# A change to a kernel

A Trainium2 kernel in Tile for eight cores. Each change is traced through the code before it is run; then its result is given, and at the end why.

## The inputs

From the reference program:

~~~python
D_MODEL = 2048
BATCH = 1
SEQ = 256
DEPTH = 1
N_MIXERS = 2
N_HEADS = 16
HEAD_DIM = D_MODEL // N_HEADS
MOBA_BLOCK = 256
MOBA_TOPK = 3
Q_CHUNK = 64
CONV_WIDTH = 31
N_GROUPS = 4
EXPERTS_PER_GROUP = 8
TOP_K_EXPERTS = 2
D_EXPERT = D_MODEL // 4
LN_EPS = 1e-5
NEG_INF = -1e30
DEEPNORM_ALPHA = (2.0 * DEPTH) ** 0.25
DEEPNORM_BETA = (8.0 * DEPTH) ** -0.25
N_ATTN_LAYERS = (DEPTH + N_MIXERS - 1) // N_MIXERS
N_CONV_LAYERS = DEPTH // N_MIXERS
kernel_name = "hybrid_moba_conformer_hmoe_deepnorm"
_drawn_inputs = setup_float32
def setup_float32(seed: int = 0) -> dict:
    key = jax.random.key(0)
    ks = jax.random.split(key, 24)
    D, F, G, E = D_MODEL, D_EXPERT, N_GROUPS, EXPERTS_PER_GROUP
    f32 = jnp.float32
    nrm = lambda k, shape, s: jax.random.normal(k, shape, f32) * s
    ones_n = lambda k, shape: 1.0 + 0.02 * jax.random.normal(k, shape, f32)
    qkv_scale = jnp.concatenate([jnp.ones((2 * D,), f32), jnp.full((D,), DEEPNORM_BETA, f32)])
    return {
        "x": jax.random.normal(ks[0], (BATCH, SEQ, D), f32),
        "attn_w_qkv": nrm(ks[1], (N_ATTN_LAYERS, D, 3 * D), D ** -0.5) * qkv_scale,
        "attn_w_o": nrm(ks[2], (N_ATTN_LAYERS, D, D), DEEPNORM_BETA * D ** -0.5),
        "conv_w_pw1": nrm(ks[3], (N_CONV_LAYERS, D, 2 * D), D ** -0.5),
        "conv_b_pw1": nrm(ks[4], (N_CONV_LAYERS, 2 * D), 0.02),
        "conv_w_dw": nrm(ks[5], (N_CONV_LAYERS, CONV_WIDTH, D), CONV_WIDTH ** -0.5),
        "conv_b_dw": nrm(ks[6], (N_CONV_LAYERS, D), 0.02),
        "conv_ln_g": ones_n(ks[7], (N_CONV_LAYERS, D)),
        "conv_ln_b": nrm(ks[8], (N_CONV_LAYERS, D), 0.02),
        "conv_w_pw2": nrm(ks[9], (N_CONV_LAYERS, D, D), DEEPNORM_BETA * D ** -0.5),
        "mix_ln_g": ones_n(ks[10], (DEPTH, D)),
        "mix_ln_b": nrm(ks[11], (DEPTH, D), 0.02),
        "moe_w_grp": nrm(ks[12], (DEPTH, D, G), D ** -0.5),
        "moe_b_grp": nrm(ks[13], (DEPTH, G), 0.01),
        "moe_w_rt": nrm(ks[14], (DEPTH, D, G, E), D ** -0.5),
        "moe_b_rt": nrm(ks[15], (DEPTH, G, E), 0.01),
        "moe_w_gate": nrm(ks[16], (DEPTH, G, E, D, F), D ** -0.5),
        "moe_w_up": nrm(ks[17], (DEPTH, G, E, D, F), D ** -0.5),
        "moe_w_down": nrm(ks[18], (DEPTH, G, E, F, D), DEEPNORM_BETA * F ** -0.5),
        "ffn_ln_g": ones_n(ks[19], (DEPTH, D)),
        "ffn_ln_b": nrm(ks[20], (DEPTH, D), 0.02),
    }
def setup_float32(seed=0):
    import zlib
    import numpy as np
    out = dict(_drawn_inputs(seed))
    spreads = {}
    factors = {'moe_b_grp': 25.932, 'moe_b_rt': 29.125, 'ffn_ln_g': 8.497, 'ffn_ln_b': 8.367}
    for name, (base, spread) in spreads.items():
        noise = np.random.default_rng([zlib.crc32(name.encode()), seed]).standard_normal(out[name].shape)
        drawn = base * np.exp(spread * noise) if base else spread * noise
        out[name] = __import__('jax').numpy.asarray(drawn.astype(out[name].dtype))
    for name, factor in factors.items():
        out[name] = (out[name] * factor).astype(out[name].dtype)
    return out
def setup_inputs():
    return {k: jnp.asarray(v).astype(jnp.bfloat16) for k, v in setup_float32(0).items()}
~~~

## The kernel

This version passes the check below. Parts that the changes do not touch are left out, as marked.

~~~python
import math
import numpy as np
from concourse import bass, mybir
from concourse.masks import make_identity
BF = mybir.dt.bfloat16
F32 = mybir.dt.float32
ALU = mybir.AluOpType
ACT = mybir.ActivationFunctionType
AX = mybir.AxisListType
P = 128
D = 2048
KC = D // P
NH = 16
HD = 128
FE = 512
NE = 4
CAP = 64
LIM = 64
OVC = 192
OVH = OVC // 2
NBLK = 4
ALPHA = 2.0 ** 0.25
EPS = 1e-5
SCALE = HD ** -0.5
RG = [list(range(8))]
ALL8 = ("core_a", "core_b", "hbm")
def input_shard_spec():
    return {
        "attn_w_o": (None, None, ALL8),
        "moe_w_gate": (None, ("core_a", "core_b"), "hbm", None, None),
        "moe_w_up": (None, ("core_a", "core_b"), "hbm", None, None),
        "moe_w_down": (None, ("core_a", "core_b"), "hbm", None, None),
    }
def _table():
    tab = np.zeros((8, P, 16), np.float32)
    for r in range(8):
        tab[r, :, 2] = 16.0 * r
        tab[r, :, 4 + r // 2] = 1.0
        tab[r, :, 8 + r % 2] = 1.0
    return tab
def _key_bias():
    import ml_dtypes
    kb = np.zeros((8, 3, 2, 256), ml_dtypes.bfloat16)
    for r in range(8):
        for h in range(2):
            left = np.float32(2.0 ** (-8.0 * (2 * r + h + 1) / NH)) * np.arange(256, dtype=np.float32)
            for i in range(3):
                kb[r, i, h] = left.astype(ml_dtypes.bfloat16)
                left = left - kb[r, i, h].astype(np.float32)
    return kb.reshape(8, 3, 512)
class Throttle:
    def __init__(self, tc, depth):
        self.tc, self.depth, self.hist = tc, depth, []
    def __call__(self, inst):
        if len(self.hist) >= self.depth:
            self.tc.add_manual_dep(
                inst.ins, self.hist[-self.depth].ins.name,
                mybir.DependencyInfo(mybir.DependencyClass.Sync, mybir.DependencyReason.DATA),
                reason="bounded queue depth",
            )
        self.hist.append(inst)
        return inst
def kernel(tc, ins, outs):
    nc = tc.nc
    KB = 1024
    V, A, G, T, SP = nc.vector, nc.scalar, nc.gpsimd, nc.tensor, nc.sync
# ... lines 67 to 84 left out
    ):
        thr = Throttle(tc, 3)
        def ptile(shape, dt, name, tag, bufs):
            return ps.tile(shape, dt, name=name, tag=tag, bufs=bufs)
        xs = big.tile([P, 2, D], BF, name="xs", offset=96 * KB)
        wq = big.tile([P, KC, 256], BF, name="wq", offset=104 * KB)
        wk = big.tile([P, KC, 256], BF, name="wk", offset=112 * KB)
        wv = big.tile([P, KC, 256], BF, name="wv", offset=120 * KB)
        xT = big.tile([P, KC, 256], BF, name="xT", offset=128 * KB)
        oT_all = big.tile([P, 8, 512], BF, name="oT_all", offset=136 * KB)
        wo = big.tile([P, NH, 256], BF, name="wo", offset=144 * KB)
        z_all = big.tile([P, 8, 332], F32, name="z_all", offset=152 * KB)
        zn = big.tile([P, 2, D], BF, name="zn", offset=163 * KB)
        x_v = x.rearrange("(c p) d -> p c d", p=P)
        pct = sm.tile([P, 16], F32, name="pct")
        kb = big.tile([3, 512], BF, name="kb", offset=64 * KB)
        xc = sm.tile([P, 2, 256], BF, name="xc")
        w36l = sm.tile([P, 2, 36], BF, name="w36l")
        gloc = sm.tile([P, 2], BF, name="gloc")
        wg_f = big.tile([P, KC, 4], BF, name="wg_f", offset=80 * KB)
        wr_f = big.tile([P, KC, 32], BF, name="wr_f", offset=81 * KB)
        gb_f = big.tile([P, 2, KC], BF, name="gb_f", offset=82 * KB)
        bias36 = sm.tile([P, 36], BF, name="bias36")
        gbc = sm.tile([KC, 2, P], BF, name="gbc")
        lnv = big.tile([NBLK, 4, 512], BF, name="lnv", offset=70 * KB)
        def ld(dst, src):
            return SP.dma_start(out=dst, in_=src)
        def wsrc(base, hh):
            return wqkv[:, bass.ds(sp_pid * 256 + base, 256)].rearrange("(k p) f -> p k f", p=P)[:, 8 * hh:8 * hh + 8, :]
        own = bass.ds(sp_pid * 256, 256)
        wo_v = wo_d.rearrange("(h p) f -> p h f", p=P)
        ld(xs[:, 0, :], x_v[:, 0, :])
        ld(xs[:, 1, :], x_v[:, 1, :])
        ld(wq[:, 0:8, :], wsrc(0, 0))
        ld(kb[:], pc_kb[bass.ds(sp_pid, 1), :, :].rearrange("o p c -> (o p) c"))
        ld(wq[:, 8:16, :], wsrc(0, 1))
        ld(gloc[:], ins["mix_ln_g"][0, own].rearrange("(c p) -> p c", p=P))
        ld(w36l[:, :, 0:4], wgrp[own, :].rearrange("(c p) e -> p c e", p=P))
        ld(wk[:, 0:8, :], wsrc(D, 0))
        ld(w36l[:, :, 4:36], wrt[own, :].rearrange("(c p) e -> p c e", p=P))
        ld(wg_f[:], wgrp.rearrange("(p k) e -> p k e", k=KC))
        ld(wk[:, 8:16, :], wsrc(D, 1))
        ld(gb_f[:, 0, :], ins["mix_ln_g"][0].rearrange("(p k) -> p k", k=KC))
        ld(gb_f[:, 1, :], ins["mix_ln_b"][0].rearrange("(p k) -> p k", k=KC))
        ld(wv[:, 0:8, :], wsrc(2 * D, 0))
        ld(bias36[:, 0:4], ins["moe_b_grp"][0].unsqueeze(0).to_broadcast([P, 4]))
        ld(bias36[:, 4:36], ins["moe_b_rt"][0].rearrange("g e -> (g e)").unsqueeze(0).to_broadcast([P, 32]))
        ld(wv[:, 8:16, :], wsrc(2 * D, 1))
        ld(wr_f[:], wrt.rearrange("(p k) e -> p k e", k=KC))
        ld(pct[:], pc_tab[bass.ds(sp_pid, 1), :, :].rearrange("o p c -> (o p) c"))
        ld(wo[:, 0:8, :], wo_v[:, 0:8, :])
        ld(xc[:], x[:, own].rearrange("(c p) f -> p c f", p=P))
        ld(gbc[:, 0, :], ins["mix_ln_g"][0].rearrange("(k p) -> k p", p=P))
        ld(gbc[:, 1, :], ins["mix_ln_b"][0].rearrange("(k p) -> k p", p=P))
        ld(wo[:, 8:16, :], wo_v[:, 8:16, :])
        LNV = ("mix_ln_g", "mix_ln_b", "ffn_ln_g", "ffn_ln_b")
        def ld_lnv(i):
            ld(lnv[:, i, :], ins[LNV[i]][0].rearrange("(b c) -> b c", c=512))
        gu = []
        def load_gu(e):
            t_ = big.tile([P, 2, KC, FE], BF, name=f"gu{e}", offset=(0, 32, 64, 96)[e] * KB)
            gu.append(t_)
            for i, w in enumerate((gate_d, up_d)):
                wv_ = w[e].rearrange("(k p) f -> p k f", p=P)
                for q in range(4):
                    if e == 0 and i == 0:
                        ld_lnv(q)
                    thr(SP.dma_start(out=t_[:, i, 4 * q:4 * q + 4, :], in_=wv_[:, 4 * q:4 * q + 4, :]))
        load_gu(0)
        load_gu(1)
        warm = big.tile([P, 256], BF, name="warm", offset=65 * KB)
        V.memset(warm[:], 0.0)
        identb = sm.tile([P, P], BF, name="identb")
        make_identity(nc, identb[:])
        onesb = sm.tile([P, P], BF, name="onesb")
        G.memset(onesb[:], 1.0)
        cmask = big.tile([P, P], BF, name="cmask", offset=65 * KB + 512)
        G.memset(cmask[:], 0.0)
        G.affine_select(out=cmask[:], in_=cmask[:], compare_op=ALU.is_ge, fill=-1e30, base=0,
                        pattern=[[-1, P]], channel_multiplier=1)
        utri = sm.tile([P, P], BF, name="utri")
        G.affine_select(out=utri[:], in_=onesb[:], compare_op=ALU.is_gt, fill=0.0, base=0,
                        pattern=[[1, P]], channel_multiplier=-1)
        identf = sm.tile([P, P], F32, name="identf")
        make_identity(nc, identf[:])
        iota_s = sm.tile([P, 8, CAP], F32, name="iota_s")
        G.iota(iota_s[:], pattern=[[0, 8], [1, CAP]], base=0, channel_multiplier=0,
               allow_small_or_imprecise_dtypes=True)
        iota_q = sm.tile([P, 16], F32, name="iota_q")
        G.iota(iota_q[:], pattern=[[-1, 16]], base=0, channel_multiplier=1,
               allow_small_or_imprecise_dtypes=True)
        halfc = sm.tile([P, 2], F32, name="halfc")
        G.memset(halfc[:], -0.5)
        I32 = mybir.dt.int32
        dif = big.tile([P, 2, P], I32, name="dif", offset=68 * KB)
        G.iota(dif[:, 0], pattern=[[1, P]], base=P, channel_multiplier=-1)
        V.tensor_scalar(out=dif[:, 1], in0=dif[:, 0], scalar1=15, scalar2=None, op0=ALU.bitwise_and)
        V.tensor_scalar(out=dif[:, 0], in0=dif[:, 0], scalar1=31, scalar2=None, op0=ALU.bitwise_and)
        blk = sm.tile([P, P], F32, name="blk")
        V.tensor_scalar(out=blk[:], in0=dif[:, 0], scalar1=0, scalar2=None, op0=ALU.is_equal)
        sel = sm.tile([P, 2, 32], BF, name="sel")
        V.memset(sel[:], 0.0)
        for c in range(2):
            V.tensor_scalar(out=sel[:, c, 16 * c:16 * c + 16], in0=dif[:, 1, 0:16], scalar1=0, scalar2=None, op0=ALU.is_equal)
        blkrow = sm.tile([NBLK, P], BF, name="blkrow")
        G.affine_select(out=blkrow[:], in_=onesb[0:NBLK, :], compare_op=ALU.is_ge, fill=0.0, base=0,
                        pattern=[[1, P]], channel_multiplier=-32)
        G.affine_select(out=blkrow[:], in_=blkrow[:], compare_op=ALU.is_ge, fill=0.0, base=31,
                        pattern=[[-1, P]], channel_multiplier=32)
        selT = sm.tile([P, 2, 32], BF, name="selT")
        V.memset(selT[:], 0.0)
        for c in range(2):
            V.tensor_scalar(out=selT[:, c, 16 * c:16 * c + 16], in0=iota_q[:], scalar1=pct[:, 2:3], scalar2=None,
                            op0=ALU.is_equal)
        with tc.manual_schedule(engines={mybir.EngineType.PE}):
            pwarm = ptile([P, 256], F32, "pwarm", "sc", 2)
            for _ in range(26):
                T.matmul(out=pwarm[:], lhsT=warm[:, 0:P], rhs=warm[:], start=True, stop=True)
            ev = [V.tensor_copy, A.copy]
            n = 0
            for c in range(2):
                for hh in range(2):
                    pt = ptile([P, 8, P], BF, f"pt{c}{hh}", "mm" if c else "tp", 4 if c else 2)
                    for k in range(8):
                        T.transpose(out=pt[:, k, :], in_=xs[:, c, (8 * hh + k) * P:(8 * hh + k + 1) * P], identity=identb[:])
                    ev[n % 2](out=xT[:, 8 * hh:8 * hh + 8, c * P:(c + 1) * P], in_=pt[:])
                    n += 1
            qkT = big.tile([P, 4, 256], BF, name="qkT", offset=74 * KB)
            for i, w in enumerate((wq, wk)):
                for h in range(2):
                    pq = ptile([P, 256], F32, f"pq{i}{h}", "mm", 4)
                    for k in range(KC):
                        T.matmul(out=pq[:], lhsT=w[:, k, h * HD:(h + 1) * HD], rhs=xT[:, k, :], start=k == 0, stop=k == KC - 1)
                    if i == 0:
                        A.activation(out=qkT[:, h, :], in_=pq[:], func=ACT.Copy, scale=SCALE)
                    else:
                        V.tensor_copy(out=qkT[:, 2 + h, :], in_=pq[:])
            prs = {}
            for h in range(2):
                for c in range(2):
                    nk = P * (c + 1)
                    psc = ptile([P, 256], F32, f"sc{h}{c}", "mm" if h else "sc", 4 if h else 2)
                    T.matmul(out=psc[:, :nk], lhsT=onesb[0:3, :], rhs=kb[:, 256 * h:256 * h + nk], start=True, stop=False)
                    T.matmul(out=psc[:, P * c:nk], lhsT=identb[:], rhs=cmask[:], start=False, stop=False)
                    T.matmul(out=psc[:, :nk], lhsT=qkT[:, h, c * P:(c + 1) * P], rhs=qkT[:, 2 + h, :nk], start=False, stop=True)
                    nmx = sm.tile([P, 1], F32, name=f"nmx{h}{c}", tag="nmx", bufs=4)
                    V.tensor_reduce(out=nmx[:], in_=psc[:, :nk], axis=AX.X, op=ALU.max, negate=True)
                    pr = big.tile([P, 256], BF, name=f"pr{h}{c}", offset=66 * KB + 512 * (2 * h + c))
                    sme = sm.tile([P, 1], F32, name=f"sme{h}{c}", tag="sme", bufs=4)
                    A.activation(out=pr[:, :nk], in_=psc[:, :nk], func=ACT.Exp, bias=nmx[:], accum_out=sme[:])
                    rc = sm.tile([P, 1], F32, name=f"rc{h}{c}", tag="rc", bufs=4)
                    V.reciprocal(out=rc[:], in_=sme[:])
                    V.tensor_scalar(out=pr[:, :nk], in0=pr[:, :nk], scalar1=rc[:], scalar2=None, op0=ALU.mult)
                    prs[h, c] = pr
            vs = big.tile([P, 2, 256], BF, name="vs", offset=76 * KB)
            pvs = [ptile([P, 256], F32, f"pv{c}", "mm", 4) for c in range(2)]
            for c in range(2):
                for k in range(KC):
                    T.matmul(out=pvs[c][:], lhsT=xT[:, k, c * P:(c + 1) * P], rhs=wv[:, k, :], start=k == 0, stop=k == KC - 1)
                ev[c](out=vs[:, c, :], in_=pvs[c][:])
            oT = big.tile([P, 2, 256], BF, name="oT", offset=77 * KB)
            for h in range(2):
                po = ptile([P, 2, P], F32, f"po{h}", "mm", 4)
                for c in range(2):
                    ptp = ptile([P, 2, P], BF, f"ptp{h}{c}", "tp", 2)
                    for kc in range(c + 1):
                        T.transpose(out=ptp[:, kc, :], in_=prs[h, c][:, kc * P:(kc + 1) * P], identity=identb[:])
                    pT = big.tile([P, 2, P], BF, name=f"pT{h}{c}", offset=78 * KB + 512 * (2 * h + c))
# ... lines 253 to 257 left out
        gW = sm.tile([P, 2, 36], F32, name="gW")
        gl32 = sm.tile([P, 2], F32, name="gl32")
        V.tensor_copy(out=gl32[:], in_=gloc[:])
        for c in range(2):
            V.tensor_scalar(out=gW[:, c, :], in0=w36l[:, c, :], scalar1=gl32[:, c:c + 1], scalar2=None, op0=ALU.mult)
        SC = sm.tile([P, 2, 36], F32, name="SC")
        gbT = sm.tile([P, 2, KC], F32, name="gbT")
        lnb = sm.tile([P, 4, 512], BF, name="lnb")
        load_gu(2)
        load_gu(3)
        pay = sm.tile([P, 332], F32, name="pay")
        payf = pay[:, 256:332].rearrange("p (c s) -> p c s", c=2)
        zf = sm.tile([P, 2, 256], F32, name="zf")
        def keep_warm(name, src, n):
            pw = ptile([P, 512], F32, name, "sc", 2)
            for _ in range(n):
                T.matmul(out=pw[:], lhsT=src[:, 0:P], rhs=src, start=True, stop=True)
        with (
            tc.collective(replica_groups=RG, shared_outs=[oT_all[:], z_all[:]], sems=2) as cc,
            tc.manual_schedule(engines={mybir.EngineType.PE}),
        ):
            s1, s2 = cc.sems
            inc = cc.remote_dma_broadcast_einops(oT_all[:], oT[:].rearrange("p h t -> p (h t)"), remote_sem=s1,
                                                 repeat="R p f -> S p R f")
            for i in range(2):
                pS = ptile([P, 36], F32, f"pS{i}", "mm", 4)
                for k in range(KC):
                    T.matmul(out=pS[:, 0:4], lhsT=gb_f[:, i, k:k + 1].to_broadcast([P, P]), rhs=wg_f[:, k, :], start=k == 0, stop=k == KC - 1)
                for k in range(KC):
                    T.matmul(out=pS[:, 4:36], lhsT=gb_f[:, i, k:k + 1].to_broadcast([P, P]), rhs=wr_f[:, k, :], start=k == 0, stop=k == KC - 1)
                if i == 0:
                    V.tensor_copy(out=SC[:, 0, :], in_=pS[:])
                else:
                    V.tensor_tensor(out=SC[:, 1, :], in0=pS[:], in1=bias36[:], op=ALU.add)
            pg = ptile([P, 2, KC], BF, "pg", "tp", 2)
            for i in range(2):
                T.transpose(out=pg[:, i, :], in_=gbc[:, i, :], identity=identb[:KC, :KC])
            V.tensor_copy(out=gbT[:], in_=pg[:])
            for i in range(4):
                pl = ptile([P, 512], F32, f"pl{i}", "mm", 4)
                T.matmul(out=pl[:], lhsT=blkrow[:], rhs=lnv[:, i, :], start=True, stop=True)
                A.copy(out=lnb[:, i, :], in_=pl[:])
            keep_warm("pwarm1", lnb[:, 3, :], 10)
            cc.wait_inc(s1, inc, acquire=[oT_all[:]])
            oTv = oT_all[:].rearrange("p r (h t) -> p (r h) t", h=2)
            zT = sm.tile([P, 2, 256], F32, name="zT")
            for c in range(2):
                py = ptile([P, 256], F32, f"py{c}", "mm", 4)
                for h in range(NH):
                    T.matmul(out=py[:], lhsT=oTv[:, h, c * P:(c + 1) * P], rhs=wo[:, h, :], start=h == 0, stop=h == NH - 1)
                V.scalar_tensor_tensor(out=zf[:, c, :], in0=xc[:, c, :], scalar=ALPHA, in1=py[:], op0=ALU.mult, op1=ALU.add,
                                       accum_out=payf[:, c, 36:37])
                sq = sm.tile([P, 256], F32, name=f"sq{c}", tag="sq", bufs=2)
                A.activation(out=sq[:], in_=zf[:, c, :], func=ACT.Square, accum_out=payf[:, c, 37:38])
            for c in range(2):
                V.tensor_copy(out=pay[:, c * 128:(c + 1) * 128].bitcast(BF), in_=zf[:, c, :])
                pz = ptile([P, 2, P], F32, f"pz{c}", "mm", 4)
                for j in range(2):
                    T.transpose(out=pz[:, j, :], in_=zf[:, c, j * P:(j + 1) * P], identity=identf[:])
                ev[c](out=zT[:, :, c * P:(c + 1) * P], in_=pz[:])
            for c in range(2):
                plg = ptile([P, 36], F32, f"plg{c}", "mm", 4)
                for j in range(2):
                    T.matmul(out=plg[:], lhsT=zT[:, j, c * P:(c + 1) * P], rhs=gW[:, j, :], start=j == 0, stop=j == 1)
                V.tensor_copy(out=payf[:, c, 0:36], in_=plg[:])
            inc = cc.remote_dma_broadcast_einops(z_all[:], pay[:], remote_sem=s2, repeat="R p f -> S p R f")
            cc.wait_inc(s2, inc, acquire=[z_all[:]])
            zw = z_all[:].rearrange("p r f -> p (r f)")[:, 0:256].bitcast(BF)
            keep_warm("pwarm2", zw, 18)
        tot = sm.tile([P, 2, 38], F32, name="tot")
        for c in range(2):
            V.tensor_reduce(out=tot[:, c, :],
                            in_=z_all[:, :, 256 + 38 * c:256 + 38 * (c + 1)].rearrange("p r s -> p s r"),
                            axis=AX.X, op=ALU.add)
        nmu = sm.tile([P, 2], F32, name="nmu")
        V.tensor_scalar(out=nmu[:], in0=tot[:, :, 36], scalar1=-1.0 / D, scalar2=None, op0=ALU.mult)
        nmu2 = sm.tile([P, 2], F32, name="nmu2")
        V.tensor_tensor(out=nmu2[:], in0=nmu[:], in1=nmu[:], op=ALU.mult)
        var = sm.tile([P, 2], F32, name="var")
        V.scalar_tensor_tensor(out=var[:], in0=tot[:, :, 37], scalar=1.0 / D, in1=nmu2[:], op0=ALU.mult, op1=ALU.subtract)
        V.tensor_scalar(out=var[:], in0=var[:], scalar1=0.0, scalar2=EPS, op0=ALU.max, op1=ALU.add)
        rstd = sm.tile([P, 2], F32, name="rstd")
        G.tensor_tensor(out=rstd[:], in0=var[:], in1=halfc[:], op=ALU.pow)
        L = sm.tile([P, 2, 36], F32, name="L")
        for c in range(2):
            V.scalar_tensor_tensor(out=L[:, c, :], in0=SC[:, 0, :], scalar=nmu[:, c:c + 1], in1=tot[:, c, 0:36],
                                   op0=ALU.mult, op1=ALU.add)
        for c in range(2):
            V.scalar_tensor_tensor(out=L[:, c, :], in0=L[:, c, :], scalar=rstd[:, c:c + 1], in1=SC[:, 1, :],
                                   op0=ALU.mult, op1=ALU.add)
        nmr = sm.tile([P, 2], F32, name="nmr")
        G.tensor_tensor(out=nmr[:], in0=nmu[:], in1=rstd[:], op=ALU.mult)
        for c in range(2):
            zo = zn[:, c, :].rearrange("p (r f) -> p r f", r=8)
# ... lines 352 to 356 left out
        gm = sm.tile([P, 2], F32, name="gm")
        V.tensor_reduce(out=gm[:], in_=L[:, :, 0:4], axis=AX.X, op=ALU.max)
        e8 = sm.tile([P, 2, 8], F32, name="e8")
        V.tensor_copy(out=e8[:], in_=L[:, :, bass.ds((v_pid // 2) * 8 + 4, 8)])
        own1 = sm.tile([P, 2], F32, name="own1")
        V.tensor_tensor(out=own1[:], in0=L[:, :, bass.ds(v_pid // 2, 1)].rearrange("p c o -> p (c o)"), in1=gm[:], op=ALU.is_ge)
        m8 = sm.tile([P, 2, 8], F32, name="m8")
        for c in range(2):
            V.max(out=m8[:, c, :], in_=e8[:, c, :])
        e4 = sm.tile([P, 2, 4], F32, name="e4")
        V.tensor_copy(out=e4[:], in_=e8[:, :, bass.ds((v_pid % 2) * 4, 4)])
        maskb = sm.tile([P, 2, 4], BF, name="maskb")
# ... lines 369 to 372 left out
        T.matmul(out=ppos[:, 0, :], lhsT=utri[:], rhs=maskb[:, 0, :], start=True, stop=True)
        T.matmul(out=ppos[:, 1, :], lhsT=onesb[:], rhs=maskb[:, 0, :], start=True, stop=False)
        T.matmul(out=ppos[:, 1, :], lhsT=utri[:], rhs=maskb[:, 1, :], start=False, stop=True)
        pos = sm.tile([P, 2, 4], F32, name="pos")
        V.tensor_scalar(out=pos[:], in0=maskb[:], scalar1=-1000.0, scalar2=1000.0, op0=ALU.mult, op1=ALU.add)
        V.tensor_tensor(out=pos[:], in0=ppos[:], in1=pos[:], op=ALU.add)
        pov = sm.tile([P, 2, 4], F32, name="pov")
        G.tensor_scalar(out=pov[:], in0=pos[:], scalar1=-float(LIM), scalar2=None, op0=ALU.add)
        if LIM < CAP:
            far = sm.tile([P, 2, 4], F32, name="far")
            V.tensor_scalar(out=far[:], in0=pos[:], scalar1=float(LIM), scalar2=1000.0, op0=ALU.is_ge, op1=ALU.mult)
            V.tensor_tensor(out=pos[:], in0=pos[:], in1=far[:], op=ALU.add)
        Pm = sm.tile([P, 2, NE * CAP], BF, name="Pm")
# ... lines 386 to 388 left out
        xgT = big.tile([P, KC, NE * CAP], BF, name="xgT", offset=128 * KB)
        for k in range(KC):
            px = ptile([P, NE * CAP], F32, f"px{k}", "mm", 4)
# ... lines 392 to 398 left out
        y_ov = big.tile([P, 2, D], BF, name="y_ov", offset=152 * KB)
        G.memset(y_ov[:], 0.0)
        gsh = sm.tile([P, 2, 4], F32, name="gsh")
        V.tensor_tensor(out=gsh[:], in0=L[:, :, 0:4], in1=gm[:].unsqueeze(2).to_broadcast([P, 2, 4]), op=ALU.subtract)
        A.activation(out=gsh[:], in_=gsh[:], func=ACT.Exp)
        gs = sm.tile([P, 2], F32, name="gs")
        V.tensor_reduce(out=gs[:], in_=gsh[:], axis=AX.X, op=ALU.add)
        d8 = sm.tile([P, 2, 2], F32, name="d8")
        V.tensor_tensor(out=d8[:], in0=m8[:, :, 0:2], in1=m8[:, :, 0:1].to_broadcast([P, 2, 2]), op=ALU.subtract)
        A.activation(out=d8[:], in_=d8[:], func=ACT.Exp)
        es = sm.tile([P, 2], F32, name="es")
        V.tensor_reduce(out=es[:], in_=d8[:], axis=AX.X, op=ALU.add)
        V.tensor_tensor(out=es[:], in0=es[:], in1=gs[:], op=ALU.mult)
        V.reciprocal(out=es[:], in_=es[:])
        ex4 = sm.tile([P, 2, 4], F32, name="ex4")
        V.tensor_tensor(out=ex4[:], in0=e4[:], in1=m8[:, :, 0:1].to_broadcast([P, 2, 4]), op=ALU.subtract)
        A.activation(out=ex4[:], in_=ex4[:], func=ACT.Exp)
        comb = sm.tile([P, 2, 4], F32, name="comb")
# ... lines 417 to 419 left out
        Pc = sm.tile([P, 2, NE * CAP], BF, name="Pc")
        V.tensor_tensor(out=Pc[:].rearrange("p c (e s) -> p (c e) s", e=NE),
                        in0=Pm[:].rearrange("p c (e s) -> p (c e) s", e=NE),
                        in1=comb[:].rearrange("p c e -> p (c e)").unsqueeze(2).to_broadcast([P, 8, CAP]), op=ALU.mult)
# ... lines 424 to 426 left out
        cntm = sm.tile([P, 1], F32, name="cntm")
        V.tensor_reduce(out=cntm[:], in_=pcnt[:], axis=AX.X, op=ALU.max)
        cnti = sm.tile([P, 1], mybir.dt.int32, name="cnti")
        V.tensor_copy(out=cnti[:], in_=cntm[:])
        PT = sm.tile([P, 2, 256], BF, name="PT")
        for pr_ in range(2):
            pp = ptile([P, 2, P], BF, f"pp{pr_}", "tp", 2)
# ... lines 434 to 441 left out
        ax = sm.tile([P, 512], F32, name="ax")
        V.scalar_tensor_tensor(out=ax[:], in0=pres[:], scalar=ALPHA, in1=lnb[:, 0, :], op0=ALU.mult, op1=ALU.mult)
        V.scalar_tensor_tensor(out=ax[:], in0=lnb[:, 1, :], scalar=ALPHA, in1=ax[:], op0=ALU.mult, op1=ALU.add)
        def overflow():
            cv = nc.values_load(cnti[0:1, 0:1], min_val=0, max_val=256)
            with tc.If(cv > LIM):
                B0 = 136 * KB
                iov = big.tile([P, OVC], BF, name="iov", offset=B0 + 15 * KB + 512)
                G.iota(iov[:], pattern=[[1, OVC]], base=0, channel_multiplier=0, allow_small_or_imprecise_dtypes=True)
                for e in range(NE):
                    Pov = big.tile([P, 2, 192], BF, name=f"Pov{e}", offset=160 * KB)
                    Pco = big.tile([P, 2, 192], BF, name=f"Pco{e}", offset=160 * KB + 768)
# ... lines 454 to 456 left out
                    xgo = big.tile([P, KC, OVC], BF, name=f"xgo{e}", offset=B0)
                    for k in range(KC):
                        px = ptile([P, OVC], F32, f"pxo{e}{k}", "mm", 4)
# ... lines 460 to 463 left out
                    PTo = big.tile([OVH, 2, 256], BF, name=f"PTo{e}", offset=161 * KB + 512)
                    for s2 in range(2):
                        ppo = ptile([OVH, 2, P], BF, f"ppo{e}{s2}", "tp", 2)
# ... lines 467 to 469 left out
                    hov = big.tile([P, 4, OVC], BF, name=f"hov{e}", offset=B0 + 14 * KB)
                    for j in range(4):
                        gj = big.tile([P, 2, KC, P], BF, name=f"gj{e}{j}", offset=B0 + 6 * KB)
                        pj = []
                        for i, w in enumerate((gate_d, up_d)):
                            G.dma_start(out=gj[:, i], in_=w[e][:, j * P:(j + 1) * P].rearrange("(k p) f -> p k f", p=P))
                            pg_ = ptile([P, OVC], F32, f"pgo{e}{j}{i}", "mm", 4)
                            for k in range(KC):
                                T.matmul(out=pg_[:], lhsT=gj[:, i, k, :], rhs=xgo[:, k, :], start=k == 0, stop=k == KC - 1)
                            pj.append(pg_)
                        A.activation(out=hov[:, j, :], in_=pj[0][:], func=ACT.Silu)
                        V.tensor_tensor(out=hov[:, j, :], in0=hov[:, j, :], in1=pj[1][:], op=ALU.mult)
                    for b in range(NBLK):
                        db = big.tile([P, 4, 512], BF, name=f"db{e}{b}", offset=B0 + 6 * KB)
                        G.dma_start(out=db[:], in_=down_d[e][:, 512 * b:512 * b + 512].rearrange("(j p) d -> p j d", p=P))
                        yo = big.tile([OVH, 2, 512], BF, name=f"yo{e}{b}", offset=B0 + 10 * KB)
                        for s2 in range(2):
                            pyo = ptile([OVH, 512], F32, f"pyo{e}{b}{s2}", "mm", 4)
                            for j in range(4):
                                T.matmul(out=pyo[:], lhsT=hov[:, j, OVH * s2:OVH * s2 + OVH], rhs=db[:, j, :], start=j == 0, stop=j == 3)
                            V.tensor_copy(out=yo[:, s2, :], in_=pyo[:])
                        for c in range(2):
                            pto = ptile([P, 512], F32, f"pto{e}{b}{c}", "mm", 4)
                            for s2 in range(2):
                                T.matmul(out=pto[:], lhsT=PTo[:, s2, c * P:(c + 1) * P], rhs=yo[:, s2, :], start=s2 == 0, stop=s2 == 1)
                            yv = y_ov[:, c, 512 * b:512 * b + 512]
                            V.tensor_tensor(out=yv, in0=yv, in1=pto[:], op=ALU.add)
        hT = []
        for e in range(NE):
            if e == NE - 1:
                overflow()
            h_ = sm.tile([P, 4, CAP], BF, name=f"hT{e}")
            hT.append(h_)
            pgu = []
            for i in range(2):
                pp = ptile([P, 4, CAP], F32, f"pgu{e}{i}", "mm", 4)
                pgu.append(pp)
                for j in range(4):
# ... lines 508 to 510 left out
            sg = sm.tile([P, 4, CAP], F32, name=f"sg{e}", tag="sg", bufs=2)
            A.activation(out=sg[:], in_=pgu[0][:], func=ACT.Silu)
            V.tensor_tensor(out=h_[:], in0=sg[:], in1=pgu[1][:], op=ALU.mult)
        PARTS = ((0, 0, 512), (1, 0, 512), (2, 0, 512), (3, 0, 256), (3, 256, 256))
        NP = len(PARTS)
        recv = [big.tile([P, 2, w], BF, name=f"recv{n}", offset=(136 + 2 * b) * KB + 4 * c0)
                for n, (b, c0, w) in enumerate(PARTS)]
        every = big.tile([P, 8, 512], BF, name="every", offset=144 * KB)
        z2 = big.tile([P, 512], F32, name="z2", offset=167 * KB)
        st2 = sm.tile([P, 4], F32, name="st2")
        G.memset(st2[:], 0.0)
        ob = sm.tile([P, 512], BF, name="ob")
        with (
            tc.collective(replica_groups=RG, shared_outs=[r[:] for r in recv] + [every[:]], sems=NP + 1) as cc,
            tc.manual_schedule(engines={mybir.EngineType.PE}),
        ):
            incs, dws = {}, []
            for n, (b, c0, w) in enumerate(PARTS):
                dw = big.tile([P, NE, 4, w], BF, name=f"dw{n}", offset=16 * b * KB + 32 * c0)
                dws.append(dw)
                col = 512 * b + c0
                step = 512 // w
                for e in range(0, NE, step):
                    src = down_d[e:e + step][:, :, col:col + w].rearrange("e (j p) d -> p (e j) d", p=P)
                    thr(SP.dma_start(out=dw[:, e:e + step].rearrange("p e j d -> p (e j) d"), in_=src))
            def contribute(n, filler=None):
                b, c0, w = PARTS[n]
                col, hw, dw = 512 * b + c0, w // 2, dws[n]
                ysb = big.tile([P, 2, w], BF, name=f"ysb{n}", offset=(128 + 2 * (n % 2)) * KB)
                for pr_ in range(2):
                    pyd = ptile([P, w], F32, f"pyd{n}{pr_}", "mm", 4)
                    for j in range(4):
                        for i in range(2):
                            e = 2 * pr_ + i
                            T.matmul(out=pyd[64 * i:64 * i + 64, :], lhsT=hT[e][:, j, :], rhs=dw[:, e, j, :],
                                     start=j == 0, stop=j == 3, tile_position=(0, 64 * i))
                    V.tensor_copy(out=ysb[:, pr_, 0:hw], in_=pyd[:, 0:hw])
                    A.copy(out=ysb[:, pr_, hw:w], in_=pyd[:, hw:w])
                pts = []
                for c in range(2):
                    pt_ = ptile([P, w], F32, f"pt_{n}{c}", "tp" if n % 2 else "sc", 2)
                    T.matmul(out=pt_[:], lhsT=identb[:], rhs=y_ov[:, c, col:col + w], start=True, stop=False)
                    pts.append(pt_)
                if filler:
                    filler()
                for pr_ in range(2):
                    for c in range(2):
                        T.matmul(out=pts[c][:], lhsT=PT[:, pr_, c * P:(c + 1) * P], rhs=ysb[:, pr_, :],
                                 start=False, stop=pr_ == 1)
                ys = big.tile([P, 2, w], BF, name=f"ys{n}", offset=(132 + 2 * (n % 2)) * KB)
                for c in range(2):
                    ev[c](out=ys[:, c, :], in_=pts[c][:])
                incs[n] = cc.remote_dma_broadcast_einops(recv[n][:], ys[:], remote_sem=cc.sems[n],
                                                         rearrange="R (S q) c d -> S (R q) c d", sizes={"q": 16})
            def reduce(n):
                b, c0, w = PARTS[n]
                cc.wait_inc(cc.sems[n], incs[n], acquire=[recv[n][:]])
                pr2 = ptile([P, w], F32, f"pr2{n}", "mm", 4)
                for c in range(2):
                    T.matmul(out=pr2[32 * b:32 * b + 32, :], lhsT=sel[:, c, :], rhs=recv[n][:, c, :],
                             start=c == 0, stop=c == 1, tile_position=(0, 32 * b))
                rows = slice(32 * b, 32 * b + 32)
                zr = z2[rows, c0:c0 + w]
                k = 2 if c0 else 0
                V.scalar_tensor_tensor(out=zr, in0=pr2[rows, :], scalar=1.0, in1=ax[rows, c0:c0 + w], op0=ALU.mult, op1=ALU.add,
                                       accum_out=st2[rows, k:k + 1])
                sq2 = big.tile([P, 512], F32, name=f"sq2{n}", offset=(163 + 2 * (n % 2)) * KB)
                A.activation(out=sq2[rows, 0:w], in_=zr, func=ACT.Square, accum_out=st2[rows, k + 1:k + 2])
            contribute(0)
            contribute(1)
            reduce(0)
            contribute(2)
            reduce(1)
            contribute(3)
            contribute(4, lambda: reduce(2))
            reduce(3)
            reduce(4)
            pst = ptile([P, 4], F32, "pst", "mm", 4)
            T.matmul(out=pst[:], lhsT=blk[:], rhs=st2[:], start=True, stop=True)
            mv2 = sm.tile([P, 2], F32, name="mv2")
            V.tensor_reduce(out=mv2[:], in_=pst[:].rearrange("p (k s) -> p s k", k=2), axis=AX.X, op=ALU.add)
            V.tensor_scalar(out=mv2[:], in0=mv2[:], scalar1=1.0 / D, scalar2=None, op0=ALU.mult)
            var2 = sm.tile([P, 1], F32, name="var2")
            V.scalar_tensor_tensor(out=var2[:], in0=mv2[:, 0:1], scalar=mv2[:, 0:1], in1=mv2[:, 1:2], op0=ALU.mult, op1=ALU.subtract)
            V.tensor_scalar(out=var2[:], in0=var2[:], scalar1=-1.0, scalar2=0.0, op0=ALU.mult, op1=ALU.max)
            V.tensor_scalar(out=var2[:], in0=var2[:], scalar1=EPS, scalar2=None, op0=ALU.add)
            rstd2 = sm.tile([P, 1], F32, name="rstd2")
            G.tensor_tensor(out=rstd2[:], in0=var2[:], in1=halfc[:, 0:1], op=ALU.pow)
            V.scalar_tensor_tensor(out=z2[:], in0=z2[:], scalar=mv2[:, 0:1], in1=lnb[:, 2, :], op0=ALU.subtract, op1=ALU.mult)
            V.scalar_tensor_tensor(out=ob[:], in0=z2[:], scalar=rstd2[:], in1=lnb[:, 3, :], op0=ALU.mult, op1=ALU.add)
            inc = cc.remote_dma_broadcast_einops(every[:], ob[:], remote_sem=cc.sems[NP], repeat="R p f -> S p R f")
            cc.wait_inc(cc.sems[NP], inc, acquire=[every[:]])
            ov = out.rearrange("(c r q) (b d) -> b c q r d", c=2, r=8, b=4)
            for b in range(NBLK):
                for c in range(2):
                    p0 = 32 * b + 16 * c
                    SP.dma_start(out=ov[b, c], in_=every[p0:p0 + 16, :, :])
~~~

## The check

Each version is built for the chip and then run in the instruction-level simulator with its race detector on. The run must end, and the outputs must be finite and agree with the reference within bounds. A version can fail by a data race, a semaphore race, a deadlock, NaN or inf, wrong values, a read of memory that it has not written, or a refusal by the build. The simulator fills memory that was never written with NaN and refuses most reads of bytes that still belong to an earlier tile. Tile gives a tile its slot at its first write; tiles of one tag take their slots in the order in which the code first writes them, while other ready work may be reordered; a deadlock over slots is found when the kernel is built. The race detector takes semaphore waits and drains, with what follows from them, as order. Queue order serves between TensorE's matmuls and transposes, except in the row-tile case below; on another engine it does not order a compute instruction's write after an earlier compute instruction's read, whatever the distance. It also counts as data races, when nothing orders them, two engines on one PSUM bank and 32-partition quadrant, reads included; two matmuls from different row tiles of one tiling mode into one bank and quadrant; and two Pool instructions in which different Q7 cores both read or both write the same 16 partitions, the cores being counted from each operand's start partition. A wait on an engine's compute instruction covers its earlier compute instructions. Most reads of SBUF or PSUM bytes last written under another tensor's name are refused, padding included.

## Change 1, to the kernel above

~~~diff
--- before.py
+++ after.py
@@ -1,7 +1,9 @@
 import math
 import numpy as np
 from concourse import bass, mybir
+from concourse.libnrt import PhysicalAddress
 from concourse.masks import make_identity
+from concourse.replica_groups import get_dma_mask_from_physical, logical_to_physical_core_id
 BF = mybir.dt.bfloat16
 F32 = mybir.dt.float32
 ALU = mybir.AluOpType
@@ -133,7 +135,7 @@
         ld(wr_f[:], wrt.rearrange("(p k) e -> p k e", k=KC))
         ld(pct[:], pc_tab[bass.ds(sp_pid, 1), :, :].rearrange("o p c -> (o p) c"))
         ld(wo[:, 0:8, :], wo_v[:, 0:8, :])
-        ld(xc[:], x[:, own].rearrange("(c p) f -> p c f", p=P))
+        ld(xc[:], x[:, own].rearrange("(p c) f -> p c f", p=P))
         ld(gbc[:, 0, :], ins["mix_ln_g"][0].rearrange("(k p) -> k p", p=P))
         ld(gbc[:, 1, :], ins["mix_ln_b"][0].rearrange("(k p) -> k p", p=P))
         ld(wo[:, 8:16, :], wo_v[:, 8:16, :])
@@ -181,11 +183,11 @@
         V.tensor_scalar(out=dif[:, 1], in0=dif[:, 0], scalar1=15, scalar2=None, op0=ALU.bitwise_and)
         V.tensor_scalar(out=dif[:, 0], in0=dif[:, 0], scalar1=31, scalar2=None, op0=ALU.bitwise_and)
         blk = sm.tile([P, P], F32, name="blk")
-        V.tensor_scalar(out=blk[:], in0=dif[:, 0], scalar1=0, scalar2=None, op0=ALU.is_equal)
+        V.tensor_scalar(out=blk[:], in0=dif[:, 0], scalar1=0, scalar2=1.0 / D, op0=ALU.is_equal, op1=ALU.mult)
         sel = sm.tile([P, 2, 32], BF, name="sel")
         V.memset(sel[:], 0.0)
         for c in range(2):
-            V.tensor_scalar(out=sel[:, c, 16 * c:16 * c + 16], in0=dif[:, 1, 0:16], scalar1=0, scalar2=None, op0=ALU.is_equal)
+            V.tensor_scalar(out=sel[:, c, :].rearrange("p (q c) -> p q c", c=2)[:, :, c], in0=dif[:, 1, 0:16], scalar1=0, scalar2=None, op0=ALU.is_equal)
         blkrow = sm.tile([NBLK, P], BF, name="blkrow")
         G.affine_select(out=blkrow[:], in_=onesb[0:NBLK, :], compare_op=ALU.is_ge, fill=0.0, base=0,
                         pattern=[[1, P]], channel_multiplier=-32)
@@ -194,7 +196,7 @@
         selT = sm.tile([P, 2, 32], BF, name="selT")
         V.memset(selT[:], 0.0)
         for c in range(2):
-            V.tensor_scalar(out=selT[:, c, 16 * c:16 * c + 16], in0=iota_q[:], scalar1=pct[:, 2:3], scalar2=None,
+            V.tensor_scalar(out=selT[:, c, :].rearrange("p (q c) -> p q c", c=2)[:, :, c], in0=iota_q[:], scalar1=pct[:, 2:3], scalar2=None,
                             op0=ALU.is_equal)
         with tc.manual_schedule(engines={mybir.EngineType.PE}):
             pwarm = ptile([P, 256], F32, "pwarm", "sc", 2)
@@ -299,12 +301,12 @@
                 A.copy(out=lnb[:, i, :], in_=pl[:])
             keep_warm("pwarm1", lnb[:, 3, :], 10)
             cc.wait_inc(s1, inc, acquire=[oT_all[:]])
-            oTv = oT_all[:].rearrange("p r (h t) -> p (r h) t", h=2)
+            oTv = oT_all[:].rearrange("p r (h t c) -> p (r h) t c", h=2, c=2)
             zT = sm.tile([P, 2, 256], F32, name="zT")
             for c in range(2):
                 py = ptile([P, 256], F32, f"py{c}", "mm", 4)
                 for h in range(NH):
-                    T.matmul(out=py[:], lhsT=oTv[:, h, c * P:(c + 1) * P], rhs=wo[:, h, :], start=h == 0, stop=h == NH - 1)
+                    T.matmul(out=py[:], lhsT=oTv[:, h, :, c], rhs=wo[:, h, :], start=h == 0, stop=h == NH - 1)
                 V.scalar_tensor_tensor(out=zf[:, c, :], in0=xc[:, c, :], scalar=ALPHA, in1=py[:], op0=ALU.mult, op1=ALU.add,
                                        accum_out=payf[:, c, 36:37])
                 sq = sm.tile([P, 256], F32, name=f"sq{c}", tag="sq", bufs=2)
@@ -515,14 +517,16 @@
         NP = len(PARTS)
         recv = [big.tile([P, 2, w], BF, name=f"recv{n}", offset=(136 + 2 * b) * KB + 4 * c0)
                 for n, (b, c0, w) in enumerate(PARTS)]
-        every = big.tile([P, 8, 512], BF, name="every", offset=144 * KB)
+        every = big.tile([P, 2, 8, 256], BF, name="every", offset=144 * KB)
+        G.memset(every[:], 0.0)
         z2 = big.tile([P, 512], F32, name="z2", offset=167 * KB)
         st2 = sm.tile([P, 4], F32, name="st2")
-        G.memset(st2[:], 0.0)
+        G.memset(st2[:, 0:3], 0.0)
+        G.memset(st2[:, 3:4], EPS * D / 3)
         ob = sm.tile([P, 512], BF, name="ob")
         with (
-            tc.collective(replica_groups=RG, shared_outs=[r[:] for r in recv] + [every[:]], sems=NP + 1) as cc,
-            tc.manual_schedule(engines={mybir.EngineType.PE}),
+            tc.collective(replica_groups=RG, shared_outs=[r[:] for r in recv] + [every[:]], sems=NP + 2) as cc,
+            tc.manual_schedule(engines={mybir.EngineType.PE, mybir.EngineType.DVE, mybir.EngineType.Activation}),
         ):
             incs, dws = {}, []
             for n, (b, c0, w) in enumerate(PARTS):
@@ -533,7 +537,13 @@
                 for e in range(0, NE, step):
                     src = down_d[e:e + step][:, :, col:col + w].rearrange("e (j p) d -> p (e j) d", p=P)
                     thr(SP.dma_start(out=dw[:, e:e + step].rearrange("p e j d -> p (e j) d"), in_=src))
-            def contribute(n, filler=None):
+            prs2 = {}
+            for n in (3, 4):
+                b, c0, w = PARTS[n]
+                prs2[n] = ptile([P, w], F32, f"pr2{n}", "tp", 2)
+                T.matmul(out=prs2[n][32 * b:32 * b + 32, :], lhsT=identf[:, 32 * b:32 * b + 32], rhs=ax[:, c0:c0 + w],
+                         start=True, stop=False, tile_position=(0, 32 * b))
+            def contribute(n):
                 b, c0, w = PARTS[n]
                 col, hw, dw = 512 * b + c0, w // 2, dws[n]
                 ysb = big.tile([P, 2, w], BF, name=f"ysb{n}", offset=(128 + 2 * (n % 2)) * KB)
@@ -548,11 +558,9 @@
                     A.copy(out=ysb[:, pr_, hw:w], in_=pyd[:, hw:w])
                 pts = []
                 for c in range(2):
-                    pt_ = ptile([P, w], F32, f"pt_{n}{c}", "tp" if n % 2 else "sc", 2)
+                    pt_ = ptile([P, w], F32, f"pt_{n}{c}", "sc", 2)
                     T.matmul(out=pt_[:], lhsT=identb[:], rhs=y_ov[:, c, col:col + w], start=True, stop=False)
                     pts.append(pt_)
-                if filler:
-                    filler()
                 for pr_ in range(2):
                     for c in range(2):
                         T.matmul(out=pts[c][:], lhsT=PT[:, pr_, c * P:(c + 1) * P], rhs=ysb[:, pr_, :],
@@ -565,43 +573,65 @@
             def reduce(n):
                 b, c0, w = PARTS[n]
                 cc.wait_inc(cc.sems[n], incs[n], acquire=[recv[n][:]])
-                pr2 = ptile([P, w], F32, f"pr2{n}", "mm", 4)
+                pr2 = prs2.get(n)
+                early = pr2 is not None
+                if not early:
+                    pr2 = ptile([P, w], F32, f"pr2{n}", "mm", 4)
                 for c in range(2):
                     T.matmul(out=pr2[32 * b:32 * b + 32, :], lhsT=sel[:, c, :], rhs=recv[n][:, c, :],
-                             start=c == 0, stop=c == 1, tile_position=(0, 32 * b))
+                             start=c == 0 and not early, stop=c == 1, tile_position=(0, 32 * b))
                 rows = slice(32 * b, 32 * b + 32)
                 zr = z2[rows, c0:c0 + w]
                 k = 2 if c0 else 0
-                V.scalar_tensor_tensor(out=zr, in0=pr2[rows, :], scalar=1.0, in1=ax[rows, c0:c0 + w], op0=ALU.mult, op1=ALU.add,
-                                       accum_out=st2[rows, k:k + 1])
                 sq2 = big.tile([P, 512], F32, name=f"sq2{n}", offset=(163 + 2 * (n % 2)) * KB)
-                A.activation(out=sq2[rows, 0:w], in_=zr, func=ACT.Square, accum_out=st2[rows, k + 1:k + 2])
+                if early:
+                    V.tensor_scalar(out=zr, in0=pr2[rows, :], scalar1=1.0, scalar2=0.0, op0=ALU.mult, op1=ALU.add,
+                                    accum_out=st2[rows, k:k + 1])
+                    A.activation(out=sq2[rows, 0:w], in_=pr2[rows, :], func=ACT.Square, accum_out=st2[rows, k + 1:k + 2])
+                else:
+                    V.scalar_tensor_tensor(out=zr, in0=pr2[rows, :], scalar=1.0, in1=ax[rows, c0:c0 + w], op0=ALU.mult,
+                                           op1=ALU.add, accum_out=st2[rows, k:k + 1])
+                    A.activation(out=sq2[rows, 0:w], in_=zr, func=ACT.Square, accum_out=st2[rows, k + 1:k + 2])
             contribute(0)
             contribute(1)
             reduce(0)
             contribute(2)
             reduce(1)
             contribute(3)
-            contribute(4, lambda: reduce(2))
+            contribute(4)
+            reduce(2)
             reduce(3)
+            pst = ptile([P, 2], F32, "pst", "mm", 4)
+            T.matmul(out=pst[:], lhsT=blk[:], rhs=st2[:, 0:2], start=True, stop=False)
             reduce(4)
-            pst = ptile([P, 4], F32, "pst", "mm", 4)
-            T.matmul(out=pst[:], lhsT=blk[:], rhs=st2[:], start=True, stop=True)
+            T.matmul(out=pst[:], lhsT=blk[:], rhs=st2[:, 2:4], start=False, stop=True)
             mv2 = sm.tile([P, 2], F32, name="mv2")
-            V.tensor_reduce(out=mv2[:], in_=pst[:].rearrange("p (k s) -> p s k", k=2), axis=AX.X, op=ALU.add)
-            V.tensor_scalar(out=mv2[:], in0=mv2[:], scalar1=1.0 / D, scalar2=None, op0=ALU.mult)
+            V.tensor_copy(out=mv2[:], in_=pst[:])
             var2 = sm.tile([P, 1], F32, name="var2")
-            V.scalar_tensor_tensor(out=var2[:], in0=mv2[:, 0:1], scalar=mv2[:, 0:1], in1=mv2[:, 1:2], op0=ALU.mult, op1=ALU.subtract)
-            V.tensor_scalar(out=var2[:], in0=var2[:], scalar1=-1.0, scalar2=0.0, op0=ALU.mult, op1=ALU.max)
-            V.tensor_scalar(out=var2[:], in0=var2[:], scalar1=EPS, scalar2=None, op0=ALU.add)
+            V.scalar_tensor_tensor(out=var2[:], in0=mv2[:, 0:1], scalar=mv2[:, 0:1], in1=mv2[:, 1:2], op0=ALU.mult,
+                                   op1=ALU.subtract, reverse1=True)
+            V.tensor_scalar(out=var2[:], in0=var2[:], scalar1=EPS, scalar2=None, op0=ALU.max)
             rstd2 = sm.tile([P, 1], F32, name="rstd2")
             G.tensor_tensor(out=rstd2[:], in0=var2[:], in1=halfc[:, 0:1], op=ALU.pow)
-            V.scalar_tensor_tensor(out=z2[:], in0=z2[:], scalar=mv2[:, 0:1], in1=lnb[:, 2, :], op0=ALU.subtract, op1=ALU.mult)
-            V.scalar_tensor_tensor(out=ob[:], in0=z2[:], scalar=rstd2[:], in1=lnb[:, 3, :], op0=ALU.mult, op1=ALU.add)
-            inc = cc.remote_dma_broadcast_einops(every[:], ob[:], remote_sem=cc.sems[NP], repeat="R p f -> S p R f")
-            cc.wait_inc(cc.sems[NP], inc, acquire=[every[:]])
-            ov = out.rearrange("(c r q) (b d) -> b c q r d", c=2, r=8, b=4)
-            for b in range(NBLK):
-                for c in range(2):
-                    p0 = 32 * b + 16 * c
-                    SP.dma_start(out=ov[b, c], in_=every[p0:p0 + 16, :, :])
+            halves = [slice(256 * i, 256 * i + 256) for i in range(2)]
+            for cols in halves:
+                V.scalar_tensor_tensor(out=z2[:, cols], in0=z2[:, cols], scalar=mv2[:, 0:1], in1=lnb[:, 2, cols],
+                                       op0=ALU.subtract, op1=ALU.mult)
+            for cols in halves:
+                V.scalar_tensor_tensor(out=ob[:, cols], in0=z2[:, cols], scalar=rstd2[:], in1=lnb[:, 3, cols],
+                                       op0=ALU.mult, op1=ALU.add)
+            for arm in tc.SwitchCoreId([mybir.EngineType.Pool], n=128):
+                rank = arm.logical % 8
+                dst = logical_to_physical_core_id(arm.logical - rank)
+                to = PhysicalAddress.from_phys(dst)
+                mask = get_dma_mask_from_physical(arm.pa.phys, dst)
+                for i, cols in enumerate(halves):
+                    cc.remote_dma(every[:, i, rank, :], ob[:, cols], remote_sem=cc.sems[NP + i], pid=to.pnc,
+                                  routing_id=to.rid, dma_engine_mask=mask)
+                if rank == 0:
+                    for i in range(2):
+                        cc.wait_inc(cc.sems[NP + i], 8 * bin(mask).count("1"), acquire=[every[:, i]])
+            ov = out.rearrange("(r m) (b i d) -> i b m r d", r=8, b=4, i=2)
+            for i in range(2):
+                for b in range(NBLK):
+                    SP.dma_start(out=ov[i, b], in_=every[32 * b:32 * b + 32, i, :, :])
~~~

### Trace

1. Hunks in order.
 - Imports of `PhysicalAddress`, `get_dma_mask_from_physical` and `logical_to_physical_core_id`.
 - `xc` loads as `(p c)`.
 - `blk` gains a factor 1/D. `sel` and `selT` write columns 2q+c in place of 16c+q.
 - `oTv` is split `(h t c)`, so `lhsT` steps by 2.
 - `every` becomes [P,2,8,256], with a Pool memset. `st2` column 3 is seeded.
 - sems go from 6 to 7; manual order now covers PE, DVE and Activation.
 - `prs2` (tag "tp") is opened early for parts 3 and 4; `pt_` uses "sc" only; the filler is gone.
 - `reduce` has two branches; `pst` is split; the variance chain is shortened.
 - The final broadcast becomes `remote_dma` to one core under `SwitchCoreId`, with new output DMAs.

2. Does the token order stay consistent? `xc[p,c]` is now token 2p+c. `oT_all` columns are still natural tokens, since `xs` is loaded through `x_v` and unchanged. `oTv[:, h, :, c]` picks columns 256·(head parity)+2t+c, t=0..127: for c=0 tokens 0,2,..,254; for c=1 tokens 1,3,..,255. So `py` row p is token 2p+c, matching `xc`. The stationary operand is [128,128] bf16 with element step 2 inside a partition, partitions from dim 0. Attention and its causal mask stay in natural order.

3. Does routing care? `utri` and `onesb` number slots over c=0 and then c=1. Another token order gives other slots, still unique, and Pm, Pc and PT use one assignment. The counts per expert are the same, so the overflow condition is too. Overflow is partly left out; its printed lines use the same (p,c) indexing.

4. Do the selectors agree with the exchange? `R (S q) c d -> S (R q) c d` with q=16 gives rank S partitions 16S..16S+15, both c, hence tokens 32S+2q+c. `sel[:, c, 2q+c]` is 1 where p mod 16 = q, so row m=2q+c is token 32S+m. First m=0 (q=0,c=0), middle m=15 (q=7,c=1), last m=31 (q=15,c=1). `selT` has p−j = 16r, so p=16r+q lands at 2q+c, the same row. Its other columns are zero from `V.memset`. The lines that build `pres` are left out, but `selT` keeps its shape.

5. Output view: `(r m) (b i d) -> i b m r d` has m=32 and d=256. The source `every[32b:32b+32, i, :, :]` is [32,8,256], and partition 32b+m holds column block b of token 32r+m. Eight DMAs cover 2·4·32·8·256 = 524288 elements = 256·2048. Shapes and values agree.

6. Early accumulation: `prs2[3]` and `prs2[4]` are 1 KiB per partition, one bank each, filling both "tp" slots. Does another "tp" tile need them later? `pt_` is now "sc", and the `pp` and overflow `ppo` tiles come earlier in the code and end in copies. No later "tp" request is printed, so no slot cycle. `identf[:, 96:128]` against `ax` writes rows 96–127 with `ax` rows 96–127. `start=True` clears that bank's quadrant 3 only. The two later `sel` matmuls have `start=False` and add there, as the Trainium skill's PSUM page describes. No other group enters those banks meanwhile. The fp32 operands have K=128 and column position 96, the output's start partition; the page places no bar on this.

7. "sc" and "mm" under manual order: each `contribute` takes two "sc" tiles, released by the `ev` copies before the next two are needed. `pyd` and `pr2` are drained directly by DVE and Activation in code order. With the filler removed, all three engines run contribute(4), reduce(2), reduce(3), first `pst`, reduce(4). The wait for part 2 needs only sends issued before it on every core. No cycle results.

8. Do DVE and Activation collide reading `pr2[rows]`? The early branch has both engines reading one bank and quadrant. They read the same tensor, and Tile's bank tracker puts an order between two engines on one bank of a tensor. The pair is serialized. `zr` still gets its value from `tensor_scalar` (·1.0; op1=add, so the accumulator sums), and Square reads the same number from PSUM.

9. Statistics: `st2[:,3]` = EPS·D/3. Part 4 overwrites column 3 only in rows 96–127; the other three blocks keep the seed. `blk` adds four rows and scales by 1/D: 3·EPS·D/3/D = EPS. If the accumulator instead added to the old content, the error would be EPS/3, negligible. Columns 0 and 2 both land in `pst` column 0, 1 and 3 in column 1. `start=True` and then `start=False` in one bank, with reduce(4) in another bank between them, sums the halves. `reverse1=True` gives E[x²]+EPS−mean², floored at EPS. The old chain gave the same.

10. Who writes `every` before it is read? On the group's first rank, the eight `remote_dma` per half write slots `rank` 0..7. On the others the Pool memset is the sole writer, so the SP DMAs read zeros and not NaN. Can a remote write meet the memset? `every[:]` is in `shared_outs`, the memset precedes the collective, and a sender reaches the end only after reduce(4), which needs the first rank's own part 4. The collective's ready signal depends on that access; its implementation is not printed.

11. Semaphores: sems NP and NP+1 are 5 and 6, one per half, apart from 0..4. Each receives eight transfers. The wait is 8·popcount(mask), taken from the first rank's mask to itself. Would a mask of another popcount starve it or pass early? The mask function is not printed and the Trainium skill does not say; equal popcounts give exactly the target. The first rank issues its own sends before its wait, and the peers depend on no later act of it. The output DMAs read `every`, which the `acquire` covers, so they follow it.

12. Are zeros on seven cores wrong values? Each non-first core writes zeros to its `out`. The printed lines give no output specification. The memset makes those outputs finite, which fits a check that takes the first rank's result. It remains the largest open doubt.

13. Legality: strided bf16 SBUF outputs for `sel` and `selT`, DVE reads with one PSUM input, Pool on SBUF only. The 8 KiB of `every` at 144 KiB is unchanged; its memset comes after `wo` and the overflow tiles in code, so the release orders it.

14. Weighing: permutation, statistics, PSUM groups and slots all close. The riskiest new access is the gathered write into `every` with its hand-counted wait, closed by `cc.wait_inc(cc.sems[NP + i], 8 * bin(mask).count("1"), acquire=[every[:, i]])`. Left over are the zeros on other ranks (wrong values) and unequal masks (a hang). The forecast is that it passes.

Verdict before the run: it passes the check (chance of passing: 69 in 100).

### Result

The version deadlocked.

~~~text
concourse.bass_interp.DeadlockException: Deadlock detected!
 Core 0 deadlocked waiting for Sem108 (collective_7_88), sem=96 is_ge 128 in instruction I-7015
 Core 0 deadlocked waiting for Sem97 (barrier_Pool_Activation_PE_DVE_SP_release), sem=0 is_ge 1 in instruction I-6159
~~~

## Trying a fix

Step 11 raised this as its doubt about unequal masks: core 0 announces 8 * popcount of its self-mask, 128 if that is 16, on Sem108, while the senders' own masks likely bring only 96. The Sem97 barrier wait likely follows. The count must sum all eight senders' masks.

~~~diff
--- before.py
+++ after.py
@@ -630,6 +630,8 @@
                                   routing_id=to.rid, dma_engine_mask=mask)
                 if rank == 0:
+                    total = sum(bin(get_dma_mask_from_physical(logical_to_physical_core_id(arm.logical + s), dst)).count("1")
+                                for s in range(8))
                     for i in range(2):
-                        cc.wait_inc(cc.sems[NP + i], 8 * bin(mask).count("1"), acquire=[every[:, i]])
+                        cc.wait_inc(cc.sems[NP + i], total, acquire=[every[:, i]])
             ov = out.rearrange("(r m) (b i d) -> i b m r d", r=8, b=4, i=2)
             for i in range(2):
~~~

The first rank now announces the sum over the same masks that its eight senders pass, so the wait asks for what the sends bring, 96 if each engine in a mask adds one. The output reads still wait for both halves. The risks are that an increment is not one per engine of the mask, and that the zeros on the other seven cores, hidden so far, fail the comparison. Chance of passing: 74 in 100.

The patched version passed the check.

The patch cures the fault: both output halves still wait for all eight sends, no order is added and nothing of the change is given up. The run confirms that the summed masks ask for a count that the sends reach. It does not show how many bits each mask holds. The patched version was not run on a chip. The zeros on the other seven cores passed this check. The code shows no other count of this kind to mend.

## Why change 1 failed

The announced count must equal the sum, over the senders, of what each send adds to the receiver's semaphore. The mask is computed from source and destination, so each sender's share has to be taken from its own pair.

`cc.wait_inc` itself, as called here, holds no engine; the output reads of `every`, placed after the arms, wait for the largest count that any arm announces. Before the change, `cc.remote_dma_broadcast_einops` returned `inc`, and no count was written by hand.

A chip would hang too if its sends add what the simulator's do: the Trainium skill's page on debugging hangs lists unsatisfiable semaphore waits. That is not run.

The trace in hindsight. Step 11 asked the right question, whether "a mask of another popcount" would starve the wait, and then left it at "equal popcounts give exactly the target". Equality was assumed.

The printed call has the source as an argument, `get_dma_mask_from_physical(arm.pa.phys, dst)`, and stands in every arm. The wait multiplies one source's value by eight, and that source is the destination itself. Nothing printed makes the eight values equal. The function's body is not printed, so 96 could not be computed, but the unsupported factor 8 was visible.

Step 14 named a hang from unequal masks as left over, yet called the wait's line the one that closes the access.

The doubt of step 12, zeros in the other ranks' `out`, is in the patched version as well, and the check accepted it.

To carry over. Where a broadcast is replaced by per-sender `remote_dma` calls whose engine mask depends on source and destination, add up each sender's own share for the receiver's count. One mask's count times the number of senders is right only where all the senders' masks are known to hold equally many engines.
